# A change to a kernel

A Trainium2 kernel in raw Bass for eight cores. Each change is traced through the code before it is run; then its result is given, and at the end why.

## The inputs

From the reference program:

~~~python
D_MODEL = 1024
BATCH = 32
SEQ = 256
DEPTH = 2
DEC_BATCH = 2
DEC_SEQ = 4096
PAST_LEN = 256
GRID_W = 64
N_MIXERS = 2
N_ATTN_LAYERS = (DEPTH + N_MIXERS - 1) // N_MIXERS
N_CONV_LAYERS = DEPTH // N_MIXERS
HEAD_DIM = 64
N_HEADS = D_MODEL // HEAD_DIM
N_KV_HEADS = 4
GROUP = N_HEADS // N_KV_HEADS
WINDOW = 128
BLOCK = 128
ROPE_THETA = 10000.0
CONV_WIDTH = 31
CONV_PAD = (CONV_WIDTH - 1) // 2
D_FF = 4 * D_MODEL
N_MOD = 6
DN_ALPHA = (2.0 * DEPTH) ** 0.25
DN_BETA = (8.0 * DEPTH) ** -0.25
LN_EPS = 1e-5
NEG_INF = -1e30
ATTN_SCALE = HEAD_DIM ** -0.5
def setup_inputs(seed: int = 0) -> dict:
    key = jax.random.key(seed)
    ks = jax.random.split(key, 32)
    f32 = jnp.float32
    D = D_MODEL
    nrm = lambda k, shape, s: jax.random.normal(k, shape, f32) * s
    w_q_k = nrm(ks[0], (N_ATTN_LAYERS, D, (N_HEADS + N_KV_HEADS) * HEAD_DIM), D ** -0.5)
    w_v = nrm(ks[1], (N_ATTN_LAYERS, D, N_KV_HEADS * HEAD_DIM), DN_BETA * D ** -0.5)
    return {
        "x_prompt": nrm(ks[2], (BATCH, SEQ, D), 1.0),
        "x_sample": nrm(ks[3], (DEC_BATCH, DEC_SEQ, D), 1.0),
        "cache_k": nrm(ks[4], (DEC_BATCH, N_ATTN_LAYERS, PAST_LEN, N_KV_HEADS, HEAD_DIM), 1.0),
        "cache_v": nrm(ks[5], (DEC_BATCH, N_ATTN_LAYERS, PAST_LEN, N_KV_HEADS, HEAD_DIM), DN_BETA),
        "c": nrm(ks[6], (DEC_BATCH, D), 1.0),
        "c_ctx": nrm(ks[7], (D,), 1.0),
        "ada_w": nrm(ks[8], (DEPTH, D, N_MOD * D), 0.5 * D ** -0.5),
        "ada_b": nrm(ks[9], (DEPTH, N_MOD * D), 0.02),
        "attn_w_qkv": jnp.concatenate([w_q_k, w_v], axis=-1),
        "attn_w_o": nrm(ks[10], (N_ATTN_LAYERS, D, D), DN_BETA * D ** -0.5),
        "attn_sink": nrm(ks[11], (N_ATTN_LAYERS, N_HEADS), 0.5),
        "conv_pw1_w": nrm(ks[12], (N_CONV_LAYERS, D, 2 * D), D ** -0.5),
        "conv_pw1_b": nrm(ks[13], (N_CONV_LAYERS, 2 * D), 0.02),
        "conv_dw_w": nrm(ks[14], (N_CONV_LAYERS, CONV_WIDTH, D), CONV_WIDTH ** -0.5),
        "conv_dw_b": nrm(ks[15], (N_CONV_LAYERS, D), 0.02),
        "conv_norm_g": 1.0 + nrm(ks[16], (N_CONV_LAYERS, D), 0.02),
        "conv_norm_b": nrm(ks[17], (N_CONV_LAYERS, D), 0.02),
        "conv_pw2_w": nrm(ks[18], (N_CONV_LAYERS, D, D), DN_BETA * D ** -0.5),
        "conv_pw2_b": nrm(ks[19], (N_CONV_LAYERS, D), 0.02),
        "ln1_g": 1.0 + nrm(ks[20], (DEPTH, D), 0.02),
        "ln1_b": nrm(ks[21], (DEPTH, D), 0.02),
        "mlp_w1": nrm(ks[22], (DEPTH, D, D_FF), D ** -0.5),
        "mlp_b1": nrm(ks[23], (DEPTH, D_FF), 0.02),
        "mlp_w2": nrm(ks[24], (DEPTH, D_FF, D), DN_BETA * D_FF ** -0.5),
        "mlp_b2": nrm(ks[25], (DEPTH, D), 0.02),
        "ln2_g": 1.0 + nrm(ks[26], (DEPTH, D), 0.02),
        "ln2_b": nrm(ks[27], (DEPTH, D), 0.02),
    }
~~~

## The kernel

This version passes the check below. Parts that the changes do not touch are left out, as marked.

~~~python
import numpy as np
import concourse.bass as bass
import concourse.mybir as mybir
from concourse.bass_utils import run_bass_kernel_spmd
F32 = mybir.dt.float32
BF16 = mybir.dt.bfloat16
AF = mybir.ActivationFunctionType
ALU = mybir.AluOpType
DTSZ = {F32: 4, BF16: 2}
D = 1024
ALPHA = 4.0 ** 0.25
EPS = 1e-5
SCALE = 0.125
VEC_SPECS = [("ada_b0", 48), ("ada_b1", 48), ("ln1_g0", 8), ("ln1_b0", 8), ("ln2_g0", 8), ("ln2_b0", 8),
             ("ln1_g1", 8), ("ln1_b1", 8), ("ln2_g1", 8), ("ln2_b1", 8), ("b1_0", 32), ("b1_1", 32),
             ("b2_0", 8), ("b2_1", 8), ("pw1_b", 16), ("dw_b", 8), ("cn_g", 8), ("cn_b", 8),
             ("pw2_b", 8), ("es", 8), ("valid", 2)]
VOFF = {}
_o = 0
for _n, _c in VEC_SPECS:
    VOFF[_n] = _o
    _o += _c
NVEC = _o
PIECES = ([f"ada{l}_{j}{h}" for l in range(2) for j in range(6) for h in "ab"] + ["kv", "wqa", "wqb", "woa", "wob"] +
          [f"w{i}_{l}_{f}{h}" for l in range(2) for i in (1, 2) for f in range(4) for h in "ab"] +
          ["pvala", "pvalb", "pgatea", "pgateb", "dg0", "dg1", "pw2a", "pw2b"])
PIDX = {n: i for i, n in enumerate(PIECES)}
class Signal:
    def __init__(self, nc, name, known):
        self.name, self.sem, self.known = name, nc.alloc_semaphore(name), known
        self.count, self.values = 0, {}
    def on(self, event, by=1):
        assert event not in self.values, (self.name, event)
        self.count += by
        self.values[event] = self.count
        return self.sem, by
    def at(self, event):
        return self.known[event] if self.known is not None else 1
class After:
    def __init__(self, engine):
        self.engine, self.passed = engine, {}
    def wait_ge(self, signal, event):
        value = signal.at(event)
        if self.passed.get(signal.name, 0) < value:
            self.passed[signal.name] = value
            self.engine.wait_ge(signal.sem, value)
class Banks:
    def __init__(self, known):
        self.freed, self.known, self.values = [()] * 8, known, {}
    def fill(self, pe_after, bank, group, *freed_by):
        for signal, event in self.freed[bank]:
            pe_after.wait_ge(signal, event)
        assert group not in self.values, group
        self.freed[bank] = freed_by
        self.values[group] = bank
        return bank
    def of(self, group):
        return self.known[group] if self.known is not None else 0
TILES = [[(0, 512), (512, 512)], [(0, 352), (352, 352), (704, 352)]]
OWN0 = [0, 16]
OWN = [[(0, 512), (512, 512)], [(16, 512), (528, 512)]]
NTOK = [1024, 1056]
SEGS = [[(s * 256, 256, s * 286 + 15) for s in range(4)], [(0, 1056, 0)]]
UCOLS = [4 * 286, 1056]
QBLOCKS = [(1, 0, 16, 112)] + [(n + 2, 16 + n * 128, 128, 0) for n in range(8)] + [(10, 1040, 16, 0)]
SWAP16 = [(i + 16) % 32 for i in range(32)]
def tiles(s, stage):
    return (OWN if stage in ("pw2", "mlp1") else TILES)[s]
def attn_units(s):
    out = []
    if s == 0:
        for jp in range(2):
            for b in range(8):
                out.append((len(out), jp, [("blk", b // 2 * 2), ("blk", b // 2 * 2 + 1)], b * 128, 128, [None, None], 0))
    else:
        for jp in range(2):
            for (e, qcol, nqw, mq0) in QBLOCKS:
                masks = [2 if e == 2 else 0, 3 if e == 9 else 1, None, None, None]
                out.append((len(out), jp, [("blk", e - 1), ("blk", e + 1), ("blk", e), ("ctx", 0), ("ctx", 1)], qcol, nqw, masks, mq0))
    return out
UNITS = [attn_units(0), attn_units(1)]
KEYS = [[(u[0], i) for u in UNITS[s] for i in range(len(u[2]))] for s in range(2)]
PT_SLOTS = 4
def glu_parts(s, a0, tw):
    out, x0 = [], a0
    while x0 < a0 + tw:
        for (c0, ln, u0) in SEGS[s]:
            if c0 <= x0 < c0 + ln:
                e = min(a0 + tw, c0 + ln)
                out.append((x0, e - x0, u0 + x0 - c0))
                x0 = e
                break
    return out
def hids(s, l, f, t, h):
    return [("hid", s, l, f, t, m) for m in range(4 * h, 4 * h + 4)]
def lins(s, stage, f, t, h):
    return [("lin", s, stage, f, t, m) for m in range(4 * h, 4 * h + 4)]
def linear(s, stage):
    return [x for t in range(len(tiles(s, stage))) for h in range(2) for x in lins(s, stage, 0, t, h)]
def mlp(s, l):
    nt = len(tiles(s, f"mlp{l}"))
    blocks = []
    for f in range(4):
        by_tile = [(t, h) for t in range(nt) for h in range(2)]
        by_half = [(t, h) for h in range(2) for t in range(nt)]
        o = [x for t, h in (by_tile if f == 0 else by_half) for x in hids(s, l, f, t, h)]
        o += [x for t, h in (by_tile if f == 3 else by_half) for x in lins(s, f"mlp{l}", f, t, h)]
        blocks.append(o)
    return blocks
def glu(s):
    return [("glu", s, t, m) for h in range(2) for t in range(len(TILES[s])) for m in range(4 * h, 4 * h + 4)]
def attn(s, first, per):
    plan, n = [], len(KEYS[s])
# ... lines 114 to 124 left out
def norm(key, first, r1, r2, lag=2):
    plan = [(first + c * r1, ("sq", key, c)) for c in range(8)]
    plan += [(first + c * r1 + lag, ("st", key, c)) for c in range(8)]
    end = first + 7 * r1 + lag
    plan += [(end + 1, ("var", key)), (end + 2, ("rstd", key))]
    plan += [(end + 3 + p * 2 * r2, ("nrm", key, p)) for p in range(4)]
    return plan
def merge(main, *plans):
    todo = sorted((x for p in plans for x in p), key=lambda x: x[0])
    out, i = [], 0
    for n, step in enumerate(main):
        while i < len(todo) and todo[i][0] <= n:
            out.append(todo[i][1])
            i += 1
        out.append(step)
    return out + [x for _, x in todo[i:]]
def after(main, step):
    return main.index(step) + 1
def conv_part(s, work, lead, gap, span, start):
    main, plan, at = [], [], 0
    def other(n):
        nonlocal at
        main.extend(work[at:at + n])
        at += n
    other(lead)
    for o in range(2):
        main.append(("tap", s, o, 0))
        other(gap)
        main.append(("tap", s, o, 1))
        plan += norm((s, "cn", o), start + len(main) + 1, 1, 1.2 if s == 0 else 1)
        other(span)
    return main, plan, work[at:]
def schedule():
    o = [("sec", "A")]
    o += [("ada", 0, j, h) for j in range(2) for h in range(2)] + [("coef0", 0), ("coef0", 1)]
# ... lines 160 to 166 left out
    main = [("rk", "halo", m) for m in range(2)] + [("v", 1, b) for b in (0, 1, 10, 11)]
# ... lines 168 to 173 left out
    main = linear(0, "wo") + [("rq", t, m) for t in range(3) for m in range(4, 8)] + [("idle",)] * 8 + b0[0] + b0[1] + b0[2]
# ... lines 175 to 178 left out
    c0, b1 = mlp(1, 0), mlp(0, 1)
    main = linear(1, "wo") + b0[3] + c0[0]
    plans = [norm((1, "wo", t), after(main, ("lin", 1, "wo", 0, t, 7)) + 1, 1, 1) for t in range(3)]
    x = after(main, ("lin", 0, "mlp0", 3, 0, 7)) + 2
    plans += [norm((0, "mlp0", 0), x, 1, 1.3), norm((0, "mlp0", 1), x + 12, 1, 1.3)]
    x = after(main, ("hid", 1, 0, 0, 0, 0))
    plans += [[(x + 4 * i, ("ada", 1, 3 + i // 2, i % 2)) for i in range(6)] + [(x + 30, ("coef", 3, 0)), (x + 30, ("coef", 3, 1))]]
    main += glu(0)
    part, plan, rest = conv_part(0, c0[1] + c0[2] + c0[3], 12, 3, 33, len(main))
    main += part
    main += linear(0, "pw2")
    plans += [plan] + [norm((0, "pw2", t), after(main, ("lin", 0, "pw2", 0, t, 7)) + 1 + 6 * t, 1, 1.3) for t in range(2)]
    main += rest
    x = after(main, ("lin", 1, "mlp0", 3, 0, 7)) + 1
    main += b1[0]
    plans += [norm((1, "mlp0", t), x + 10 * t, 1, 1) for t in range(3)]
    main += glu(1)
    part, plan, rest = conv_part(1, b1[1] + b1[2] + b1[3], 8, 2, 23, len(main))
    main += part
    main += linear(1, "pw2")
    plans += [plan] + [norm((1, "pw2", t), after(main, ("lin", 1, "pw2", 0, t, 7)) + 1 + 6 * t, 1, 1) for t in range(2)]
    main += rest
    c1 = mlp(1, 1)
    x = after(main, ("lin", 0, "mlp1", 3, 0, 7)) + 1
# ... lines 203 to 206 left out
def pieces_of(step):
    kind = step[0]
    if kind == "ada":
        return [f"ada{step[1]}_{step[2]}{'ab'[step[3]]}"]
    if kind in ("k", "v", "rk"):
        return ["kv"]
    if kind in ("q", "rq"):
        return ["wq" + "ab"[step[-1] // 4]]
    if kind == "hid":
        _, s, l, f, t, m = step
        return [f"w1_{l}_{f}{'ab'[m // 4]}.{s}"]
    if kind == "lin":
        _, s, stage, f, t, m = step
        name = f"w2_{stage[3]}_{f}" if stage[:3] == "mlp" else stage
        return [f"{name}{'ab'[m // 4]}.{s}"]
    if kind == "glu":
        return [f"pgate{'ab'[step[3] // 4]}.{step[1]}", f"pval{'ab'[step[3] // 4]}.{step[1]}"]
    if kind == "tap":
        return [f"dg{step[3]}.{step[1]}"]
    return []
SLOTS = 5
def place_pieces(steps):
    order, last = [], {}
    for n, step in enumerate(steps):
# ... lines 231 to 234 left out
    free, slot, before, loads = [(-1, i, None) for i in range(SLOTS)], {}, {}, {}
# ... lines 236 to 238 left out
        slot[p], before[p] = i, prev
# ... lines 240 to 242 left out
    for n, step in enumerate(steps):
# ... lines 244 to 246 left out
STEPS, SLOT, BEFORE, LAST_USE = place_pieces(schedule())
def build_program(known=None):
    nc = bass.Bass("TRN2", target_bir_lowering=False)
    dI = lambda n, s: nc.dram_tensor(n, s, F32, kind="ExternalInput").ap()
    dO = lambda n, s: nc.dram_tensor(n, s, F32, kind="ExternalOutput").ap()
    W = dI("W", [len(PIECES), 128, 8, 512])
# ... lines 253 to 260 left out
    masks_d = dI("masks", [128, 4, 128])
# ... lines 262 to 265 left out
    def sb(name, shape, dtype):
        return nc.alloc_sbuf_tensor(name, [128] + shape, dtype).ap()
    VEC = sb("VEC", [NVEC], F32)
    MODS = sb("MODS", [2, 48, 2], F32)
    COEF = sb("COEF", [4, 2, 5, 8], F32)
    CTMP = sb("CTMP", [8], F32)
    EPSC = sb("EPSC", [2], F32)
    CIN = sb("CIN", [8, 2], F32)
    SILUC = sb("SILUC", [8, 2], BF16)
    MEANW = sb("MEANW", [128], BF16)
    ONES = sb("ONES", [64], BF16)
    MASKS = sb("MASKS", [4, 128], BF16)
    RING = [sb(f"RING{i}", [8, 512], BF16) for i in range(SLOTS)]
    RP = sb("RP", [8, 1024], F32)
    H = [sb("HP", [8, 1024], BF16), sb("HS", [8, 1056], BF16)]
    RS_BYTES, X_BYTES = 8 * 1056 * 4, 64 * 1024
    ARENA = sb("ARENA", [(RS_BYTES + X_BYTES) // 4], F32)
    ps = nc.alloc_psum_tensor("ps", [128, 8, 512], F32).ap()
    def view(at, shape, dtype):
        cnt = int(np.prod(shape))
        assert at % 4 == 0 and at + cnt * DTSZ[dtype] <= RS_BYTES + X_BYTES, at
        ap = ARENA[:, at // 4:(at + cnt * DTSZ[dtype] + 3) // 4]
        if dtype != F32:
            ap = ap.bitcast(dtype)[:, 0:cnt]
        if len(shape) > 1:
            names = " ".join(f"d{i}" for i in range(len(shape)))
            ap = ap.rearrange(f"p ({names}) -> p {names}", **{f"d{i}": n for i, n in enumerate(shape)})
        return ap
    R = [RP, view(0, [8, 1056], F32)]
    X0 = RS_BYTES
    Q = [view(X0 + 32768, [8, 1024], BF16), view(0, [8, 1056], BF16)]
    KT = [view(X0 + 24576, [2, 1024], BF16), view(16896, [2, 1536], BF16)]
    VA = [view(X0 + 28672, [8, 4, 64], BF16), view(23040, [12, 4, 64], BF16)]
    KC, VC = view(29184, [2, 256], BF16), view(30208, [2, 4, 64], BF16)
    XH = view(X0, [8, 512], F32)
    PT = view(X0, [PT_SLOTS, 1024], BF16)
    DEN = view(X0 + 8192, [2, 512], F32)
    RT = view(X0 + 12288, [2, 512], F32)
    HT = [view(X0 + 12288 + i * 2048, [512], F32) for i in range(3)]
    UP = [view(X0, [8, UCOLS[s]], BF16) for s in range(2)]
    HH = view(X0 + 16384, [8, 512], BF16)
    KOUT, VOUT = view(X0 + 49152, [2, 1024], F32), view(X0 + 57344, [8, 256], F32)
    ROPE = view(X0 + 49152, [2, 1536], F32)
    ACC = view(X0 + 49152, [8, 512], F32)
    ZB = [view(X0 + 18432 + i * 1024, [512], BF16) for i in range(4)]
    ZQ = [view(X0 + 22528 + i * 1024, [512], BF16) for i in range(4)]
    SG = [view(X0 + 18432 + i * 2048, [512], F32) for i in range(2)]
    RSTD = [view(X0 + 26624 + i * 2048, [512], F32) for i in range(2)]
    HID = [view(X0 + 30720, [8, NTOK[s]], BF16) for s in range(2)]
    def vcol(name, i=0):
        o = VOFF[name] + i
        return VEC[:, o:o + 1]
    def vrange(name, n):
        return VEC[:, VOFF[name]:VOFF[name] + n]
    def cf(sub, cond, k, c):
        return COEF[:, sub, cond, k, c:c + 1]
    def z_of(key, c):
        s, stage, t = key
        if stage == "cn":
            return ACC[:, c, :]
        a0, tw = tiles(s, stage)[t]
        return R[s][:, c, a0:a0 + tw]
    def width(key):
        return 512 if key[1] == "cn" else tiles(key[0], key[1])[key[2]][1]
    NEXT = {"wo": ("mlp0", 1), "mlp0": ("pw1", 2), "pw2": ("mlp1", 3)}
    KEY_ORDER = [x[1] for x in STEPS if x[0] == "sq" and x[2] == 0]
    KEY_NO = {key: n for n, key in enumerate(KEY_ORDER)}
    CHUNKS = [(x[1], x[2]) for x in STEPS if x[0] == "sq"]
    CHUNK_NO = {x: n for n, x in enumerate(CHUNKS)}
    SC_ORDER = [(x[1], x[2]) for x in STEPS if x[0] == "sc"]
    SC_NO = {x: n for n, x in enumerate(SC_ORDER)}
    DEN_ORDER = [(x[1], x[2]) for x in STEPS if x[0] == "den"]
    HT_ORDER = [x for x in STEPS if x[0] == "hid" and x[1:3] == (0, 0)]
    HT_NO = {x: n for n, x in enumerate(HT_ORDER)}
    GLUS = [x for x in STEPS if x[0] == "glu"]
    GLU_NO = {x: n for n, x in enumerate(GLUS)}
    ROPES = [x for x in STEPS if x[0] in ("rk", "rq")]
    ROPE_NO = {x: n for n, x in enumerate(ROPES)}
    made = {}
    def signal(name):
        made[name] = Signal(nc, name, known[0][name] if known else None)
        return made[name]
    vec_in, cond_in, mask_in, rope_in = signal("vec_in"), signal("cond_in"), signal("mask_in"), signal("rope_in")
    w_in = [signal(f"w_in{i}") for i in range(SLOTS)]
    xp_in, xs_in = [signal(f"xp_in{t}") for t in range(2)], [signal(f"xs_in{t}") for t in range(3)]
    xr_in, xh_in, kc_in, vc_in = signal("xr_in"), signal("xh_in"), signal("kc_in"), signal("vc_in")
    k_out, v_out = signal("k_out"), signal("v_out")
    y_out = [signal(f"y_out{i}") for i in range(4)]
    const_set, silu_set, es_set = signal("const_set"), signal("silu_set"), signal("es_set")
    ada_mm, mods_set, coef_set = signal("ada_mm"), signal("mods_set"), signal("coef_set")
    prep_h, prep_r = signal("prep_h"), signal("prep_r")
    k_mm, v_mm, q_mm, rope_mm = signal("k_mm"), signal("v_mm"), signal("q_mm"), signal("rope_mm")
    k_set, v_set, q_set = signal("k_set"), signal("v_set"), signal("q_set")
    k_copy, v_copy = signal("k_copy"), signal("v_copy")
    rope_a, rope_b, rope_sin, rope_set = signal("rope_a"), signal("rope_b"), signal("rope_sin"), signal("rope_set")
    sc_mm, exp_set, masked, pv_mm = signal("sc_mm"), signal("exp_set"), signal("masked"), signal("pv_mm")
    den_set, den_ln, rec_set, ao_set = signal("den_set"), signal("den_ln"), signal("rec_set"), signal("ao_set")
    lin_mm, acc_set = signal("lin_mm"), signal("acc_set")
# ... lines 364 to 366 left out
    gate_mm, val_mm, gate_set, up_set, up_zero = signal("gate_mm"), signal("val_mm"), signal("gate_set"), signal("up_set"), signal("up_zero")
    tap_mm, conv_set, swish_set, fin_set = signal("tap_mm"), signal("conv_set"), signal("swish_set"), signal("fin_set")
    banks = Banks(known[1] if known else None)
    DONE = {"ada": ada_mm, "k": k_mm, "v": v_mm, "q": q_mm, "rk": rope_mm, "rq": rope_mm, "lin": lin_mm, "hid": hid_mm,
            "glu": val_mm, "tap": tap_mm}
    def square_by_dve(step):
        _, s, l, f, t, m = step
        return s == 0 and l == 0
    def hid_ready(step):
        return (hid_d if square_by_dve(step) else hid_a), step
    def pe_program(pe):
        q = After(pe)
        n = {"lin": 0, "st": 0, "po": 0}
        pool = {"A": {"lin": list(range(8)), "po": [], "st": []},
                "B": {"lin": [4, 5], "po": [(2, 3), (6, 7)], "st": []},
                "C": {"lin": [4, 5], "po": [(2, 3)], "st": [(6, 7)]},
                "C2": {"lin": [4, 5], "po": [(2, 3), (6, 7)], "st": []},
                "D": {"lin": [0, 1, 2, 3], "po": [], "st": [(4, 5), (6, 7)]}}
        section = pool["A"]
        def bank(kind):
            n[kind] += 1
            return section[kind][n[kind] % len(section[kind])]
        def weights(p):
            q.wait_ge(w_in[SLOT[p]], p)
            return RING[SLOT[p]]
        for step in STEPS:
            kind = step[0]
            if kind == "sec":
                section = pool[step[1]]
            elif kind == "ada":
                _, l, j, h = step
                slot = weights(pieces_of(step)[0])
                q.wait_ge(silu_set, "silu")
                b = banks.fill(q, bank("lin"), step, (mods_set, step))
                for m in range(4):
                    for kc in range(8):
                        for g in range(4):
                            i = pe.matmul(ps[32 * g:32 * g + 32, b, 2 * m:2 * m + 2], slot[:, kc, m * 128 + 32 * g:m * 128 + 32 * g + 32], SILUC[:, kc, :], start=kc == 0, stop=kc == 7)
                i.then_inc(*ada_mm.on(step))
            elif kind == "k":
                _, s, t, m = step
                a0, tw = TILES[0][t]
                slot = weights("kv")
                b = banks.fill(q, bank("lin"), step, (k_set, step), (k_copy, step))
                for kc in range(8):
                    q.wait_ge(prep_h, (0, "qkv", t, kc))
                    i = pe.matmul(ps[:, b, 0:tw], slot[:, kc, m * 128:(m + 1) * 128], H[0][:, kc, a0:a0 + tw], start=kc == 0, stop=kc == 7)
                i.then_inc(*k_mm.on(step))
# ... lines 415 to 432 left out
            elif kind == "q":
# ... lines 434 to 437 left out
                for kc in range(8):
                    q.wait_ge(prep_h, (0, "qkv", t, kc))
                    i = pe.matmul(ps[:, b, 0:tw], slot[:, kc, m % 4 * 128:(m % 4 + 1) * 128], H[0][:, kc, a0:a0 + tw], start=kc == 0, stop=kc == 7)
                i.then_inc(*q_mm.on(step))
            elif kind in ("rk", "rq"):
# ... lines 443 to 446 left out
                for kc in range(8):
                    q.wait_ge(prep_h, ("halo", kc) if t == "halo" else (1, "qkv", t, kc))
                    i = pe.matmul(ps[:, b, 0:tw], slot[:, kc, m % 4 * 128:(m % 4 + 1) * 128], src[:, kc, a0:a0 + tw], start=kc == 0, stop=kc == 7)
                i.then_inc(*rope_mm.on(step))
# ... lines 451 to 468 left out
            elif kind == "pv":
# ... lines 470 to 491 left out
                for half in range(2):
                    mm = pe.matmul(ps[64 * half:64 * half + 64, den_bank, 0:4 * nqw], ONES, p_ap[:, half, :], start=i == 0, stop=i == len(keys) - 1)
                mm.then_inc(*pv_mm.on(step))
            elif kind == "lin":
                _, s, stage, f, t, m = step
# ... lines 497 to 501 left out
                for kc in range(8):
                    if stage == "wo":
                        q.wait_ge(ao_set, (s, len(UNITS[s]) - 1))
                    elif stage == "pw2":
                        q.wait_ge(swish_set, (s, t, kc))
                    else:
                        q.wait_ge(*hid_ready(("hid", s, int(stage[3]), f, t, kc)))
                    i = pe.matmul(ps[:, b, 0:tw], slot[:, kc, m % 4 * 128:(m % 4 + 1) * 128], src[:, kc, c0:c0 + tw], start=kc == 0, stop=kc == 7)
                i.then_inc(*lin_mm.on(step))
            elif kind == "hid":
# ... lines 512 to 515 left out
                for kc in range(8):
                    q.wait_ge(prep_h, (s, f"mlp{l}", t, kc))
                    i = pe.matmul(ps[:, b, 0:tw], slot[:, kc, m % 4 * 128:(m % 4 + 1) * 128], H[s][:, kc, a0:a0 + tw], start=kc == 0, stop=kc == 7)
                i.then_inc(*hid_mm.on(step))
            elif kind == "st":
# ... lines 521 to 528 left out
                q.wait_ge(ln_sq, key + (c,))
                pe.matmul(ps[:, st_banks[1], 0:tw], MEANW, ZQ[no][:, 0:tw], start=c == 0, stop=c == 7).then_inc(*ln_mm.on(key + (c,)))
            elif kind == "glu":
                _, s, t, m = step
                a0, tw = TILES[s][t]
                for what, p in zip(("gate", "val"), pieces_of(step)):
                    slot = weights(p)
                    b = banks.fill(q, bank("lin"), (what,) + step, (gate_set, step) if what == "gate" else (up_set, step))
                    for kc in range(8):
                        q.wait_ge(prep_h, (s, "pw1", t, kc))
                        i = pe.matmul(ps[:, b, 0:tw], slot[:, kc, m % 4 * 128:(m % 4 + 1) * 128], H[s][:, kc, a0:a0 + tw], start=kc == 0, stop=kc == 7)
                    i.then_inc(*(gate_mm if what == "gate" else val_mm).on(step))
            elif kind == "tap":
                _, s, o, g = step
                slot = weights(f"dg{g}.{s}").rearrange("p c n -> p (c n)")
                q.wait_ge(up_set, ("glu", s, len(TILES[s]) - 1, 7))
                if s == 1:
                    q.wait_ge(up_set, "edges")
                for i in range(4):
                    banks.fill(q, i, step + (i,), (conv_set, (s, o, 4 * g + i)))
                for w in range(31):
                    for i in range(4):
                        rows = slice(32 * i, 32 * i + 32)
                        for j in range(4):
                            if s == 0:
                                src = UP[0][rows, g * 4 + j, :].rearrange("p (s u) -> p s u", u=286)[:, 2 * o:2 * o + 2, w:w + 256]
                            else:
                                src = UP[1][rows, g * 4 + j, 1 + o * 512 + w:1 + o * 512 + w + 512]
                            mm = pe.matmul(ps[32 * j:32 * j + 32, i, 0:512], slot[rows, w * 128 + 32 * j:w * 128 + 32 * j + 32], src, start=w == 0, stop=w == 30)
                mm.then_inc(*tap_mm.on(step))
    def act_program(act):
        q = After(act)
        q.wait_ge(cond_in, "c")
        act.activation(SILUC, CIN, AF.Silu).then_inc(*silu_set.on("silu"))
        q.wait_ge(vec_in, "vec")
        act.activation(vrange("es", 8), vrange("es", 8), AF.Exp).then_inc(*es_set.on("es"))
        q.wait_ge(const_set, "meanw")
        for step in STEPS:
            kind = step[0]
            if kind == "prep0":
# ... lines 569 to 572 left out
                for c in range(8):
                    act.activation(H[s][:, c, a0:a0 + tw], R[s][:, c, a0:a0 + tw], AF.Identity, bias=cf(0, s, 1, c), scale=cf(0, s, 0, c)).then_inc(*prep_h.on((s, "qkv", t, c)))
            elif kind == "preph":
                q.wait_ge(xh_in, "x")
                for c in range(8):
                    act.activation(HH[:, c, :], XH[:, c, :], AF.Identity, bias=cf(0, 1, 1, c), scale=cf(0, 1, 0, c)).then_inc(*prep_h.on(("halo", c)))
            elif kind == "k":
                _, s, t, m = step
                a0, tw = TILES[0][t]
                q.wait_ge(k_mm, step)
                act.activation(KT[0][:, m, a0:a0 + tw], ps[:, banks.of(step), 0:tw], AF.Copy).then_inc(*k_set.on(step))
            elif kind == "v":
                _, s, blk = step
                q.wait_ge(v_mm, step)
                act.activation(VA[s][:, blk, :, :], ps[:, banks.of(step), 0:256].rearrange("p (j d) -> p j d", j=4), AF.Copy).then_inc(*v_set.on(step))
            elif kind == "sc":
                _, s, k = step
# ... lines 590 to 592 left out
                if no >= PT_SLOTS:
                    q.wait_ge(pv_mm, ("pv",) + SC_ORDER[no - PT_SLOTS])
                act.activation(PT[:, no % PT_SLOTS, 0:8 * nqw].rearrange("p (j n) -> p j n", j=2), ps[:, 0:2, 0:4 * nqw], AF.Exp, scale=SCALE).then_inc(*exp_set.on(step))
            elif kind == "den":
                _, s, u = step
                den = DEN[:, u % 2, 0:4 * UNITS[s][u][4]]
                q.wait_ge(den_set, (s, u))
                act.activation(den, den, AF.Ln).then_inc(*den_ln.on((s, u)))
                q.wait_ge(den_ln, (s, u))
                act.activation(den, den, AF.Exp, scale=-1.0).then_inc(*rec_set.on((s, u)))
            elif kind == "hid":
                _, s, l, f, t, m = step
# ... lines 605 to 634 left out
            elif kind == "rstd":
                key = step[1]
                rstd = RSTD[KEY_NO[key] % 2][:, 0:width(key)]
                q.wait_ge(ln_var, key)
                act.activation(rstd, rstd, AF.Ln, bias=EPSC[:, 1:2] if key[1] == "wo" else EPSC[:, 0:1]).then_inc(*ln_lg.on(key))
                q.wait_ge(ln_lg, key)
                act.activation(rstd, rstd, AF.Exp, scale=-0.5).then_inc(*ln_rstd.on(key))
            elif kind == "nrm":
                _, key, p = step
                s, stage, t = key
                for c in (2 * p, 2 * p + 1):
                    z = z_of(key, c)
                    q.wait_ge(ln_out, key + (c,))
                    if stage == "cn":
                        h0 = OWN0[s] + t * 512
                        act.activation(H[s][:, c, h0:h0 + 512], z, AF.Silu, bias=vcol("cn_b", c), scale=vcol("cn_g", c)).then_inc(*swish_set.on((s, t, c)))
                    elif stage == "mlp1":
                        act.activation(z, z, AF.Identity, bias=vcol("ln2_b1", c), scale=vcol("ln2_g1", c)).then_inc(*fin_set.on(key + (c,)))
                    else:
                        stage2, sub = NEXT[stage]
                        a0, tw = tiles(s, stage)[t]
                        q.wait_ge(coef_set, ("coef", sub, s))
                        act.activation(H[s][:, c, a0:a0 + tw], z, AF.Identity, bias=cf(sub, s, 1, c), scale=cf(sub, s, 0, c)).then_inc(*prep_h.on((s, stage2, t, c)))
            elif kind == "glu":
                _, s, t, m = step
# ... lines 660 to 662 left out
                no = GLU_NO[step]
                q.wait_ge(ln_mm, (s, "mlp0", len(TILES[s]) - 1, 7))
                if no >= 2:
                    q.wait_ge(up_set, GLUS[no - 2])
                act.activation(SG[no % 2][:, 0:tw], ps[:, b, 0:tw], AF.Sigmoid, bias=vcol("pw1_b", 8 + m)).then_inc(*gate_set.on(step))
    def z_written(key, c):
        s, stage, t = key
        if stage == "cn":
            return conv_set, (s, t, c)
        return acc_set, ("lin", s, stage, 3 if stage[:3] == "mlp" else 0, t, c)
    def dve_program(dve):
# ... lines 674 to 680 left out
        for step in STEPS:
            kind = step[0]
            if kind == "ada":
                _, l, j, h = step
                o, c = j * 8 + h * 4, VOFF[f"ada_b{l}"] + j * 8 + h * 4
                q.wait_ge(ada_mm, step)
                dve.tensor_tensor(MODS[:, l, o:o + 4, :], ps[:, banks.of(step), 0:8].rearrange("p (m k) -> p m k", m=4),
                                  VEC[:, c:c + 4].unsqueeze(2).to_broadcast([128, 4, 2]), ALU.add).then_inc(*mods_set.on(step))
            elif kind == "coef0":
                cond = step[1]
                q.wait_ge(mods_set, ("ada", 0, 1, 1))
                dve.tensor_scalar(COEF[:, 0, cond, 0, :], MODS[:, 0, 8:16, cond], 1.0, None, ALU.add).then_inc(*coef_set.on(step + (0,)))
                dve.tensor_copy(COEF[:, 0, cond, 1, :], MODS[:, 0, 0:8, cond]).then_inc(*coef_set.on(step))
            elif kind == "gate0":
                cond = step[1]
                q.wait_ge(mods_set, ("ada", 0, 2, 1))
                dve.tensor_scalar(COEF[:, 0, cond, 4, :], MODS[:, 0, 16:24, cond], 1.0 / ALPHA, None, ALU.mult).then_inc(*coef_set.on(step))
            elif kind == "coef":
                _, sub, cond = step
                l, j0 = sub // 2, sub % 2 * 3
                g, b, bias = {1: ("ln1_g0", "ln1_b0", "b2_0"), 2: ("ln2_g0", "ln2_b0", "pw2_b"), 3: ("ln1_g1", "ln1_b1", "b2_1")}[sub]
                C = lambda k: COEF[:, sub, cond, k, :]
                mod = lambda j: MODS[:, l, (j0 + j) * 8:(j0 + j + 1) * 8, cond]
                q.wait_ge(mods_set, ("ada", l, j0 + 2, 1))
                if coef_last:
                    q.wait_ge(coef_set, coef_last[-1])
                coef_last.append(step)
                dve.tensor_scalar(CTMP, mod(1), 1.0, None, ALU.add).then_inc(*coef_set.on(step + (0,)))
                dve.tensor_scalar(C(2), vrange(g, 8), ALPHA, None, ALU.mult).then_inc(*coef_set.on(step + (1,)))
                dve.tensor_tensor(C(3), mod(2), vrange(bias, 8), ALU.mult).then_inc(*coef_set.on(step + (2,)))
                dve.tensor_copy(C(4), mod(2)).then_inc(*coef_set.on(step + (3,)))
# ... lines 712 to 714 left out
                q.wait_ge(coef_set, step + (2,))
                dve.scalar_tensor_tensor(C(3), vrange(b, 8), ALPHA, C(3), ALU.mult, ALU.add).then_inc(*coef_set.on(step + (6,)))
                q.wait_ge(coef_set, step + (5,))
                dve.tensor_tensor(C(1), C(1), mod(0), ALU.add).then_inc(*coef_set.on(step))
            elif kind == "k":
                _, s, t, m = step
                a0, tw = TILES[0][t]
                q.wait_ge(k_set, step)
                dve.tensor_copy(KOUT[:, m, a0:a0 + tw], ps[:, banks.of(step), 0:tw]).then_inc(*k_copy.on(step))
            elif kind == "v" and step[1] == 0:
                q.wait_ge(v_set, step)
                dve.tensor_copy(VOUT[:, step[2], :], ps[:, banks.of(step), 0:256]).then_inc(*v_copy.on(step))
            elif kind == "q":
                _, s, t, m = step
                a0, tw = TILES[0][t]
                q.wait_ge(q_mm, step)
                dve.tensor_copy(Q[0][:, m, a0:a0 + tw], ps[:, banks.of(step), 0:tw]).then_inc(*q_set.on(step))
            elif kind in ("rk", "rq"):
                _, t, m = step
# ... lines 734 to 764 left out
                dve.tensor_tensor(H[s][:, 4 * jp:4 * jp + 4, qcol:qcol + nqw], ps[:, banks.of(("po", s, u)), 0:4 * nqw].rearrange("p (g q) -> p g q", g=4),
                                  DEN[:, u % 2, 0:4 * nqw].rearrange("p (g q) -> p g q", g=4), ALU.mult).then_inc(*ao_set.on((s, u)))
            elif kind == "hid" and square_by_dve(step):
# ... lines 768 to 771 left out
                dve.scalar_tensor_tensor(HID[0][:, m, a0:a0 + tw], ps[:, b, 0:tw], vcol(f"b1_{l}", f * 8 + m), HT[HT_NO[step] % 3][:, 0:tw],
                                         ALU.add, ALU.mult).then_inc(*hid_d.on(step))
            elif kind == "lin":
                _, s, stage, f, t, m = step
# ... lines 776 to 779 left out
                if f > 0:
                    q.wait_ge(acc_set, ("lin", s, stage, f - 1, t, m))
                elif stage == "wo":
                    q.wait_ge(coef_set, ("gate0", s))
                    if s == 1:
                        q.wait_ge(xr_in, "x")
                elif stage == "pw2":
                    q.wait_ge(prep_r, (s, "pw1", len(TILES[s]) - 1, 7))
                else:
                    q.wait_ge(prep_r, (s, stage, t, m))
                dve.scalar_tensor_tensor(r, ps[:, banks.of(step), 0:tw], cf(sub, s, 4, m), r, ALU.mult, ALU.add).then_inc(*acc_set.on(step))
            elif kind == "var":
                key = step[1]
                tw = width(key)
                rstd = RSTD[KEY_NO[key] % 2][:, 0:tw]
                q.wait_ge(ln_msq, key)
                dve.tensor_tensor(rstd, ps[:, banks.of(("ln2", key)), 0:tw], rstd, ALU.subtract).then_inc(*ln_var.on(key))
            elif kind == "nrm":
                _, key, p = step
# ... lines 799 to 808 left out
            elif kind == "glu":
                _, s, t, m = step
                a0, tw = TILES[s][t]
                if t == 0 and m == 0:
                    if s == 0:
                        q.wait_ge(pv_mm, ("pv", 1, len(KEYS[1]) - 1))
                        q.wait_ge(rope_set, ROPES[-1])
                        q.wait_ge(ao_set, (1, len(UNITS[1]) - 1))
                        q.wait_ge(hid_d, HT_ORDER[-1])
                    else:
                        q.wait_ge(tap_mm, ("tap", 0, 1, 1))
                    dve.memset(UP[s], 0.0).then_inc(*up_zero.on(s))
                    q.wait_ge(up_zero, s)
                gate, val = SG[GLU_NO[step] % 2][:, 0:tw], ps[:, banks.of(("val",) + step), 0:tw]
                q.wait_ge(gate_set, step)
                q.wait_ge(val_mm, step)
                for (x0, ln, u0) in glu_parts(s, a0, tw):
                    i = dve.scalar_tensor_tensor(UP[s][:, m, u0:u0 + ln], val[:, x0 - a0:x0 - a0 + ln], vcol("pw1_b", m), gate[:, x0 - a0:x0 - a0 + ln], ALU.add, ALU.mult)
                    if x0 + ln < a0 + tw:
                        i.then_inc(*up_set.on(step + (x0,)))
                i.then_inc(*up_set.on(step))
                if s == 1 and t == 2 and m == 7:
                    q.wait_ge(up_set, step)
                    dve.tensor_scalar(UP[1][:, :, 0:16], UP[1][:, :, 0:16], vcol("valid", 0), None, ALU.mult).then_inc(*up_set.on("edge0"))
                    dve.tensor_scalar(UP[1][:, :, 1040:1056], UP[1][:, :, 1040:1056], vcol("valid", 1), None, ALU.mult).then_inc(*up_set.on("edges"))
            elif kind == "tap":
                _, s, o, g = step
                q.wait_ge(tap_mm, step)
                if o == 0:
                    q.wait_ge(rope_set, ROPES[-1])
                else:
                    q.wait_ge(swish_set, (s, 0, 7))
                for i in range(4):
                    c = g * 4 + i
                    dve.tensor_scalar(ACC[:, c, :], ps[:, banks.of(step + (i,)), 0:512], vcol("dw_b", c), None, ALU.add).then_inc(*conv_set.on((s, o, c)))
    def pool_program(pool):
        q = After(pool)
        for step in STEPS:
            kind = step[0]
            if kind == "load":
                p = step[1]
                if BEFORE[p] is not None:
                    last = LAST_USE[BEFORE[p]]
                    q.wait_ge(DONE[last[0]], last)
                pool.dma_start(out=RING[SLOT[p]], in_=W[PIDX[p.split(".")[0]]]).then_inc(*w_in[SLOT[p]].on(p, 16))
            elif kind == "preph":
                pool.dma_start(out=MASKS, in_=masks_d).then_inc(*mask_in.on("masks", 16))
                q.wait_ge(prep_h, (1, "qkv", 2, 7))
                pool.dma_start(out=KC, in_=kctx_d).then_inc(*kc_in.on("kc", 16))
                pool.dma_start(out=VC, in_=vctx_d).then_inc(*vc_in.on("vc", 16))
            elif kind in ("rk", "rq"):
                _, t, m = step
                if t == "halo":
                    sin = ROPE[:, 1, :].rearrange("p (a n) -> p a n", n=256)[:, 0:6:5, :]
                    t1, t2 = (RT[:, i, :].rearrange("p (a n) -> p a n", n=256) for i in range(2))
                    dst = KT[1][:, m, :].rearrange("p (a n) -> p a n", n=256)[:, 0:6:5, :]
                else:
                    a0, tw = TILES[1][t]
                    sin, t1, t2 = ROPE[:, 1, 240 + a0:240 + a0 + tw], RT[:, 0, 0:tw], RT[:, 1, 0:tw]
                    dst = KT[1][:, m, 240 + a0:240 + a0 + tw] if kind == "rk" else Q[1][:, m, a0:a0 + tw]
                q.wait_ge(prep_h, (1, "qkv", 2, 7))
                q.wait_ge(rope_b, step)
                pool.tensor_tensor(t2, t2, sin, ALU.mult).then_inc(*rope_sin.on(step))
                q.wait_ge(rope_sin, step)
                pool.tensor_tensor(dst, t1, t2, ALU.add).then_inc(*rope_set.on(step))
            elif kind == "sc":
                _, s, k = step
                u, i = KEYS[s][k]
                _, jp, keys, qcol, nqw, masks, mq0 = UNITS[s][u]
                if masks[i] is not None:
                    p_ap = PT[:, SC_NO[(s, k)] % PT_SLOTS, 0:8 * nqw].rearrange("p (g q) -> p g q", g=8)
                    q.wait_ge(mask_in, "masks")
                    q.wait_ge(exp_set, step)
                    pool.tensor_tensor(p_ap, p_ap, MASKS[:, masks[i], mq0:mq0 + nqw].unsqueeze(1).to_broadcast([128, 8, nqw]), ALU.mult).then_inc(*masked.on(step))
            elif kind == "sq":
                _, key, c = step
                tw, no = width(key), CHUNK_NO[(key, c)]
                q.wait_ge(*z_written(key, c))
                if no >= 4:
                    q.wait_ge(ln_mm, CHUNKS[no - 4][0] + (CHUNKS[no - 4][1],))
                pool.tensor_copy(ZB[no % 4][:, 0:tw], z_of(key, c)).then_inc(*ln_cp.on(key + (c,)))
            elif kind == "nrm" and step[1][1] in NEXT:
                _, key, p = step
                s, stage, t = key
                stage2, sub = NEXT[stage]
                for c in (2 * p, 2 * p + 1):
                    z = z_of(key, c)
                    q.wait_ge(prep_h, (s, stage2, t, c))
                    pool.tensor_scalar(z, z, cf(sub, s, 2, c), cf(sub, s, 3, c), ALU.mult, ALU.add).then_inc(*prep_r.on((s, stage2, t, c)))
    def sp_program(sp):
        q = After(sp)
        sp.dma_start(out=VEC, in_=vecs_d).then_inc(*vec_in.on("vec", 16))
        sp.dma_start(out=CIN, in_=cT).then_inc(*cond_in.on("c", 16))
        for t, (a0, tw) in enumerate(TILES[0]):
            sp.dma_start(out=RP[:, :, a0:a0 + tw], in_=xP[:, :, a0:a0 + tw]).then_inc(*xp_in[t].on("x", 16))
# ... lines 904 to 930 left out
def _fm(v):
    v = np.asarray(v, np.float32).reshape(-1, 128)
    return np.ascontiguousarray(v.T)
def _wput(out, name, w):
    for i, h in enumerate("ab"):
        out[PIDX[name + h]] = w[:, i * 512:(i + 1) * 512].reshape(8, 128, 512).transpose(1, 0, 2)
def gather_core(r):
    k = r["kP"].reshape(2, 64, 2, 1024).transpose(3, 2, 0, 1).reshape(4, 256, 4, 64)
    return k, r["vP"].transpose(1, 0, 2).reshape(4, 256, 4, 64)
_NC_CACHE = {}
# ... lines 941 to 970 left out
    def put(name, arr):
        arr = np.asarray(arr, np.float32)
        vec[:, VOFF[name]:VOFF[name] + arr.shape[1]] = arr
# ... lines 974 to 991 left out
    for core in range(8):
        b, s0 = core // 4, (core % 4) * 1024
        xp = x_prompt[4 * core:4 * core + 4].reshape(1024, 8, 128).transpose(2, 1, 0)
        def tok(lo, hi):
            out = np.zeros((hi - lo, 1024), np.float32)
            a, e = max(lo, 0), min(hi, 4096)
            out[a - lo:e - lo] = x_sample[b, a:e]
            return out
# ... lines 1000 to 1030 left out
    for core in range(8):
# ... lines 1032 to 1038 left out
~~~

## The check

Each version is built for the chip and then run in the instruction-level simulator with its race detector on. The run must end, and the outputs must be finite and agree with the reference within bounds. A version can fail by a data race, a semaphore race, a deadlock, NaN or inf, wrong values, a read of memory that it has not written, or a refusal by the build. The simulator fills memory that was never written with NaN and refuses most reads of bytes that still belong to an earlier tile.

## Change 1, to the kernel above

~~~diff
--- before.py
+++ after.py
@@ -81,6 +81,7 @@
 UNITS = [attn_units(0), attn_units(1)]
 KEYS = [[(u[0], i) for u in UNITS[s] for i in range(len(u[2]))] for s in range(2)]
 PT_SLOTS = 4
+TAP_PARTS = [range(6 * i, 6 * i + 6 if i < 4 else 31) for i in range(5)]
 def glu_parts(s, a0, tw):
     out, x0 = [], a0
     while x0 < a0 + tw:
@@ -148,9 +149,10 @@
         at += n
     other(lead)
     for o in range(2):
-        main.append(("tap", s, o, 0))
-        other(gap)
-        main.append(("tap", s, o, 1))
+        for g in range(2):
+            for part in range(5):
+                main.append(("tap", s, o, g, part))
+                other(gap)
         plan += norm((s, "cn", o), start + len(main) + 1, 1, 1.2 if s == 0 else 1)
         other(span)
     return main, plan, work[at:]
@@ -184,7 +186,7 @@
     x = after(main, ("hid", 1, 0, 0, 0, 0))
     plans += [[(x + 4 * i, ("ada", 1, 3 + i // 2, i % 2)) for i in range(6)] + [(x + 30, ("coef", 3, 0)), (x + 30, ("coef", 3, 1))]]
     main += glu(0)
-    part, plan, rest = conv_part(0, c0[1] + c0[2] + c0[3], 12, 3, 33, len(main))
+    part, plan, rest = conv_part(0, c0[1] + c0[2] + c0[3], 12, 1, 23, len(main))
     main += part
     main += linear(0, "pw2")
     plans += [plan] + [norm((0, "pw2", t), after(main, ("lin", 0, "pw2", 0, t, 7)) + 1 + 6 * t, 1, 1.3) for t in range(2)]
@@ -193,7 +195,7 @@
     main += b1[0]
     plans += [norm((1, "mlp0", t), x + 10 * t, 1, 1) for t in range(3)]
     main += glu(1)
-    part, plan, rest = conv_part(1, b1[1] + b1[2] + b1[3], 8, 2, 23, len(main))
+    part, plan, rest = conv_part(1, b1[1] + b1[2] + b1[3], 8, 1, 13, len(main))
     main += part
     main += linear(1, "pw2")
     plans += [plan] + [norm((1, "pw2", t), after(main, ("lin", 1, "pw2", 0, t, 7)) + 1 + 6 * t, 1, 1) for t in range(2)]
@@ -271,10 +273,9 @@
     CTMP = sb("CTMP", [8], F32)
     EPSC = sb("EPSC", [2], F32)
     CIN = sb("CIN", [8, 2], F32)
-    SILUC = sb("SILUC", [8, 2], BF16)
+    SILUC = sb("SILUC", [8, 128], BF16)
     MEANW = sb("MEANW", [128], BF16)
     ONES = sb("ONES", [64], BF16)
-    MASKS = sb("MASKS", [4, 128], BF16)
     RING = [sb(f"RING{i}", [8, 512], BF16) for i in range(SLOTS)]
     RP = sb("RP", [8, 1024], F32)
     H = [sb("HP", [8, 1024], BF16), sb("HS", [8, 1056], BF16)]
@@ -307,10 +308,12 @@
     KOUT, VOUT = view(X0 + 49152, [2, 1024], F32), view(X0 + 57344, [8, 256], F32)
     ROPE = view(X0 + 49152, [2, 1536], F32)
     ACC = view(X0 + 49152, [8, 512], F32)
+    ADAT = view(X0 + 63488, [16, 32], F32)
     ZB = [view(X0 + 18432 + i * 1024, [512], BF16) for i in range(4)]
     ZQ = [view(X0 + 22528 + i * 1024, [512], BF16) for i in range(4)]
     SG = [view(X0 + 18432 + i * 2048, [512], F32) for i in range(2)]
     RSTD = [view(X0 + 26624 + i * 2048, [512], F32) for i in range(2)]
+    MASKS = view(X0 + 47616, [4, 128], BF16)
     HID = [view(X0 + 30720, [8, NTOK[s]], BF16) for s in range(2)]
     def vcol(name, i=0):
         o = VOFF[name] + i
@@ -339,6 +342,7 @@
     HT_NO = {x: n for n, x in enumerate(HT_ORDER)}
     GLUS = [x for x in STEPS if x[0] == "glu"]
     GLU_NO = {x: n for n, x in enumerate(GLUS)}
+    ADAS = [x for x in STEPS if x[0] == "ada"]
     ROPES = [x for x in STEPS if x[0] in ("rk", "rq")]
     ROPE_NO = {x: n for n, x in enumerate(ROPES)}
     made = {}
@@ -354,6 +358,7 @@
     const_set, silu_set, es_set = signal("const_set"), signal("silu_set"), signal("es_set")
     ada_mm, mods_set, coef_set = signal("ada_mm"), signal("mods_set"), signal("coef_set")
     prep_h, prep_r = signal("prep_h"), signal("prep_r")
+    ada_turned = signal("ada_turned")
     k_mm, v_mm, q_mm, rope_mm = signal("k_mm"), signal("v_mm"), signal("q_mm"), signal("rope_mm")
     k_set, v_set, q_set = signal("k_set"), signal("v_set"), signal("q_set")
     k_copy, v_copy = signal("k_copy"), signal("v_copy")
@@ -397,11 +402,9 @@
                 _, l, j, h = step
                 slot = weights(pieces_of(step)[0])
                 q.wait_ge(silu_set, "silu")
-                b = banks.fill(q, bank("lin"), step, (mods_set, step))
-                for m in range(4):
-                    for kc in range(8):
-                        for g in range(4):
-                            i = pe.matmul(ps[32 * g:32 * g + 32, b, 2 * m:2 * m + 2], slot[:, kc, m * 128 + 32 * g:m * 128 + 32 * g + 32], SILUC[:, kc, :], start=kc == 0, stop=kc == 7)
+                b = banks.fill(q, bank("lin"), step, (ada_turned, step))
+                for kc in range(8):
+                    i = pe.matmul(ps[:, b, :], SILUC[:, kc, :], slot[:, kc, :], start=kc == 0, stop=kc == 7)
                 i.then_inc(*ada_mm.on(step))
             elif kind == "k":
                 _, s, t, m = step
@@ -539,14 +542,15 @@
                         i = pe.matmul(ps[:, b, 0:tw], slot[:, kc, m % 4 * 128:(m % 4 + 1) * 128], H[s][:, kc, a0:a0 + tw], start=kc == 0, stop=kc == 7)
                     i.then_inc(*(gate_mm if what == "gate" else val_mm).on(step))
             elif kind == "tap":
-                _, s, o, g = step
+                _, s, o, g, part = step
                 slot = weights(f"dg{g}.{s}").rearrange("p c n -> p (c n)")
                 q.wait_ge(up_set, ("glu", s, len(TILES[s]) - 1, 7))
                 if s == 1:
                     q.wait_ge(up_set, "edges")
-                for i in range(4):
-                    banks.fill(q, i, step + (i,), (conv_set, (s, o, 4 * g + i)))
-                for w in range(31):
+                if part == 0:
+                    for i in range(4):
+                        banks.fill(q, i, ("tap", s, o, g, i), (conv_set, (s, o, 4 * g + i)))
+                for w in TAP_PARTS[part]:
                     for i in range(4):
                         rows = slice(32 * i, 32 * i + 32)
                         for j in range(4):
@@ -559,7 +563,7 @@
     def act_program(act):
         q = After(act)
         q.wait_ge(cond_in, "c")
-        act.activation(SILUC, CIN, AF.Silu).then_inc(*silu_set.on("silu"))
+        act.activation(SILUC.rearrange("p c (a k) -> p c a k", k=2), CIN.unsqueeze(2).to_broadcast([128, 8, 64, 2]), AF.Silu).then_inc(*silu_set.on("silu"))
         q.wait_ge(vec_in, "vec")
         act.activation(vrange("es", 8), vrange("es", 8), AF.Exp).then_inc(*es_set.on("es"))
         q.wait_ge(const_set, "meanw")
@@ -684,8 +688,18 @@
                 _, l, j, h = step
                 o, c = j * 8 + h * 4, VOFF[f"ada_b{l}"] + j * 8 + h * 4
                 q.wait_ge(ada_mm, step)
-                dve.tensor_tensor(MODS[:, l, o:o + 4, :], ps[:, banks.of(step), 0:8].rearrange("p (m k) -> p m k", m=4),
-                                  VEC[:, c:c + 4].unsqueeze(2).to_broadcast([128, 4, 2]), ALU.add).then_inc(*mods_set.on(step))
+                if step != ADAS[0]:
+                    q.wait_ge(mods_set, ADAS[ADAS.index(step) - 1])
+                if (l, j, h) == (0, 2, 0):
+                    q.wait_ge(v_out, "v")
+                dve.transpose(ADAT.rearrange("p b k -> p (b k)"), ps[:, banks.of(step), :]).then_inc(*ada_turned.on(step))
+                q.wait_ge(ada_turned, step)
+                for g in range(4):
+                    rows = slice(32 * g, 32 * g + 32)
+                    i = dve.tensor_tensor(MODS[rows, l, o:o + 4, :], ADAT[rows, g:16:4, 0:2], VEC[rows, c:c + 4].unsqueeze(2).to_broadcast([32, 4, 2]), ALU.add)
+                    if g < 3:
+                        i.then_inc(*mods_set.on(step + (g,)))
+                i.then_inc(*mods_set.on(step))
             elif kind == "coef0":
                 cond = step[1]
                 q.wait_ge(mods_set, ("ada", 0, 1, 1))
@@ -816,9 +830,12 @@
                         q.wait_ge(ao_set, (1, len(UNITS[1]) - 1))
                         q.wait_ge(hid_d, HT_ORDER[-1])
                     else:
-                        q.wait_ge(tap_mm, ("tap", 0, 1, 1))
-                    dve.memset(UP[s], 0.0).then_inc(*up_zero.on(s))
-                    q.wait_ge(up_zero, s)
+                        q.wait_ge(tap_mm, ("tap", 0, 1, 1, 4))
+                    if s == 0:
+                        pads = UP[0].rearrange("p c (s u) -> p c s u", u=286)
+                        dve.memset(pads[:, :, :, 0:15], 0.0).then_inc(*up_zero.on("left"))
+                        dve.memset(pads[:, :, :, 271:286], 0.0).then_inc(*up_zero.on("right"))
+                        q.wait_ge(up_zero, "right")
                 gate, val = SG[GLU_NO[step] % 2][:, 0:tw], ps[:, banks.of(("val",) + step), 0:tw]
                 q.wait_ge(gate_set, step)
                 q.wait_ge(val_mm, step)
@@ -831,8 +848,8 @@
                     q.wait_ge(up_set, step)
                     dve.tensor_scalar(UP[1][:, :, 0:16], UP[1][:, :, 0:16], vcol("valid", 0), None, ALU.mult).then_inc(*up_set.on("edge0"))
                     dve.tensor_scalar(UP[1][:, :, 1040:1056], UP[1][:, :, 1040:1056], vcol("valid", 1), None, ALU.mult).then_inc(*up_set.on("edges"))
-            elif kind == "tap":
-                _, s, o, g = step
+            elif kind == "tap" and step[4] == 4:
+                _, s, o, g, part = step
                 q.wait_ge(tap_mm, step)
                 if o == 0:
                     q.wait_ge(rope_set, ROPES[-1])
@@ -840,7 +857,7 @@
                     q.wait_ge(swish_set, (s, 0, 7))
                 for i in range(4):
                     c = g * 4 + i
-                    dve.tensor_scalar(ACC[:, c, :], ps[:, banks.of(step + (i,)), 0:512], vcol("dw_b", c), None, ALU.add).then_inc(*conv_set.on((s, o, c)))
+                    dve.tensor_scalar(ACC[:, c, :], ps[:, banks.of(("tap", s, o, g, i)), 0:512], vcol("dw_b", c), None, ALU.add).then_inc(*conv_set.on((s, o, c)))
     def pool_program(pool):
         q = After(pool)
         for step in STEPS:
~~~

### Trace

1. Hunks in order.
 - `TAP_PARTS`: five ranges, 0–5, 6–11, 12–17, 18–23, 24–30.
 - `conv_part`: each tap step becomes five, with `other(gap)` after each; the callers' gap and span change.
 - `SILUC` grows to [8,128]; the dedicated `MASKS` buffer goes.
 - `ADAT` appears at X0+63488; `MASKS` becomes a view at X0+47616.
 - New `ADAS` and signal `ada_turned`.
 - PE `ada`: 8 matmuls of 512 columns; the bank is freed by `ada_turned`.
 - PE `tap`: fills banks 0–3 only at part 0.
 - ACT: broadcast Silu.
 - DVE `ada`: transpose, then four adds per quadrant.
 - DVE `glu`: the full memset of `UP` becomes pad memsets for s=0 only.
 - DVE `tap`: evacuates at part 4.

2. `ada` values. `SILUC` column a*2+k holds condition k, so PSUM row p holds condition p%2 and column n holds output n. 32×32 block transposes give ADAT[32g+i, b, k] = ps[32g+k, 32b+i]. `ADAT[rows, g:16:4, 0:2]` takes b = g, g+4, g+8, g+12, that is outputs 128m+32g+i, for conditions 0 and 1. That is the old layout of `MODS`. The matmul output is 512 fp32, exactly one bank, and all add operands start in the same quadrant. The values agree.

3. `ADAT` reuse. Does the next transpose overwrite it before the adds have read it? `q.wait_ge(mods_set, ADAS[ADAS.index(step) - 1])` closes this: the previous step's last add carries that event. The first add waits on `ada_turned`.

4. `ADAT` against its neighbours. Bytes 63488–65536 are `VOUT` block 7 and the tail of `ACC`. `VOUT` comes after prep and `coef0`, which wait on `mods_set` of `("ada", 0, 1, 1)`. From (0,2,0) on, `q.wait_ge(v_out, "v")` covers the outgoing DMA; its producer is in left-out `sp_program`. ACC is written after `glu(0)`. The (1,3..5) ada steps are planned at x to x+20, and `coef` 3 waits for the last. `ROPE` ends at 61440. No fault is established here.

5. `UP` pads. UP[0] segments occupy 286s+15 to 286s+271, and the two memsets cover 0–15 and 271–286 of each segment. Tap reads reach w+256 ≤ 286. For UP[1], `glu` writes 0–1056, and taps read 1 to 1+512+30+512 = 1055. All bytes read are written. The waits before the s=0 memset remain, and the s=1 wait now names the last part. Clean.

6. Tap accumulation. `start=w == 0` occurs in part 0 and `stop=w == 30` in part 4, so banks 0–3 stay open over the parts. Each part signals `tap_mm` under its own name, and the DVE uses part 4. The names `("tap", s, o, g, i)` are used both in `fill` and in `of`. They agree.

7. What runs in the gaps? `other(1)` after part 0 inserts a `hid` or `lin`. If the section is "D", its lin pool is `[0, 1, 2, 3]`. Part 0 has set `freed[i]` to `(conv_set, (s, o, 4 * g + i))`. The gap step's `banks.fill` would wait for that event on PE. DVE raises it only after `tap_mm` of part 4, which PE issues later: a cycle. The section choice and the first lines of `hid` are left out, so "D" cannot be read directly. Of the printed pools, A, B and C2 have no `st` pair, while the norms here need one, leaving C or D. C reserves `po` for attention, already finished before `linear(1, "wo")`. D is therefore very probable, and with it a hang late in the run.

8. `MASKS` extent. [4,128] bf16 is 1024 bytes: X0+47616 to 48640. `HID[1]` is 8·1056·2 = 16896 bytes from 30720, ending at 47616, so it just clears. `ROPE` starts at 49152, clear. `Q[0]` is `view(X0 + 32768, [8, 1024], BF16)`: 16384 bytes, ending at 49152. MASKS lies inside it: offset 14848, chunk 7 starts at 14336, so the overlap is `Q[0][:, 7, 256:768]`.

9. Is that overlap in time closed? The DMA is the first pool instruction of step `preph`: `pool.dma_start(out=MASKS, in_=masks_d)`. The wait on `prep_h` `(1, "qkv", 2, 7)` comes after it and covers KC and VC only. Before it, pool's printed waits are those of `load` steps, on `DONE` of a ring slot's last matmul. None is on `q_set`, or on the score matmuls that read `Q[0]`. `q` in DVE writes `Q[0][:, m, a0:a0 + tw]` for chunk 7 in both token tiles, and waits only on `q_mm`. Its write is not ordered with the mask DMA.

10. Could `preph` lie after all of stream 0's attention, behind a useful load wait? `preph` produces the halo that `("rk", "halo", m)` reads, and that begins the `main` preceding `linear(0, "wo")`. Attention 0 must finish before that `wo`, and the section between, with linears in banks 4 and 5 and two `po` pairs, fits attention 0 merged with those rope steps. So `preph` probably precedes reads of `Q[0]` that are still to come. `mask_in` is waited on only by pool's masking multiply, which protects nothing in `Q[0]`. The page on DMA says the completion semaphore is the ordering an author has; here neither Q's writer nor its reader consults it. The exact placement is in left-out lines of `schedule`.

11. Effect. The DMA replaces queries of chunk 7 with mask values, or the DVE copy replaces the masks. Either way two engines touch the same bytes with nothing between them. The previous dedicated buffer needed no wait, and none was added with the move.

12. Weighing. Two serious faults stand: an unordered mask DMA inside `Q[0]`, early in the run, and a probable PE–DVE cycle at the first gap inside a tap, much later. The race is met first in simulated time, and its missing wait is visible in the printed pool code. The version is expected to fail with a data race over the `MASKS`/`Q[0]` bytes; the hang is the next most likely report.

Verdict before the run: it fails with a data race (chance of passing: 4 in 100).

### Result

The version failed with a data race.

~~~text
RaceCondition: Single-core race (core 0)
WRITE(ARENA) without proper synchronization with prior op WRITE(ARENA) that updates mask_in to 16, but this WRITE only waited on mask_in >= 0. The prior op is SDMA packets on SWDGE queue 0 (qPoolDynamic) engines 0,1,2,3,4,5,6,7,8,9,10,11,12,13,14,15 (#9 on engine 0).
Prior Instruction I-18818 :  PL DMACopy out=[dt.bfloat16@ARENA_set+40704:[[49664, 128], [1, 512]]] in=[dt.float32@masks_set:[[512, 128], [1, 512]]] queue=qPoolDynamic mode=Copy oob_is_err=True cce_op=AluOpType.bypass single_packet=False ant_dge_precooked=False  update:S[mask_in]+=16
Current Instruction I-16352 : DVE TensorCopy out=[dt.bfloat16@ARENA_set+40448:[[49664, 128], [1, 512]]] in=[dt.float32@ps_set+1024:[[4096, 128], [1, 512]]]  update:S[q_set]++1
~~~

## Trying a fix

Steps 8 and 9 found it: the DMA at +40704 fills `MASKS`, the DVE copy at +40448 writes `Q[0][:, 7, 0:512]`. The load can follow stream 0's last `pv`; the first masked `sc` supplies that place. Step 7's probable cycle needs banks outside 0 to 3.

~~~diff
--- before.py
+++ after.py
@@ -382,5 +382,5 @@
     def pe_program(pe):
         q = After(pe)
-        n = {"lin": 0, "st": 0, "po": 0}
+        n = {"lin": 0, "st": 0, "po": 0, "tap": False}
         pool = {"A": {"lin": list(range(8)), "po": [], "st": []},
                 "B": {"lin": [4, 5], "po": [(2, 3), (6, 7)], "st": []},
@@ -391,5 +391,6 @@
         def bank(kind):
             n[kind] += 1
-            return section[kind][n[kind] % len(section[kind])]
+            choices = [4, 5, 6, 7] if kind == "lin" and n["tap"] else section[kind]
+            return choices[n[kind] % len(choices)]
         def weights(p):
             q.wait_ge(w_in[SLOT[p]], p)
@@ -548,4 +549,5 @@
                 if s == 1:
                     q.wait_ge(up_set, "edges")
+                n["tap"] = part < 4
                 if part == 0:
                     for i in range(4):
@@ -870,5 +872,4 @@
                 pool.dma_start(out=RING[SLOT[p]], in_=W[PIDX[p.split(".")[0]]]).then_inc(*w_in[SLOT[p]].on(p, 16))
             elif kind == "preph":
-                pool.dma_start(out=MASKS, in_=masks_d).then_inc(*mask_in.on("masks", 16))
                 q.wait_ge(prep_h, (1, "qkv", 2, 7))
                 pool.dma_start(out=KC, in_=kctx_d).then_inc(*kc_in.on("kc", 16))
@@ -895,4 +896,7 @@
                 if masks[i] is not None:
                     p_ap = PT[:, SC_NO[(s, k)] % PT_SLOTS, 0:8 * nqw].rearrange("p (g q) -> p g q", g=8)
+                    if "masks" not in mask_in.values:
+                        q.wait_ge(pv_mm, ("pv", 0, len(KEYS[0]) - 1))
+                        pool.dma_start(out=MASKS, in_=masks_d).then_inc(*mask_in.on("masks", 16))
                     q.wait_ge(mask_in, "masks")
                     q.wait_ge(exp_set, step)
~~~

The wait on stream 0's last `pv` puts the mask DMA after every write and read of `Q[0]`; only stream 1 uses masks. Gap linears avoid the open tap banks, and by the printed plans no `st` group is open then: its last step falls at index 10 of a span of at least 13. The risks are a stream 1 `sc` placed before that `pv`, which is unlikely, and faults in left-out lines. Chance of passing: 80 in 100.

The patched version passed the check.

The run confirms that with both changes the version completes with agreeing values; it was not run on a chip. The mask DMA now truly follows stream 0's last `pv`, so the race is cured. What is given up is the early load: Pool now waits for it at the first masked `sc`. That this `pv` covers every read of `Q[0]` rests on left-out score lines. The `n["tap"]` change was not tested alone.

## Why change 1 failed

The rule that decides the case comes from the message: a DMA's write and an engine's write to the same bytes need synchronization between them, and nothing in the printed waits supplies it. In the original kernel the separate `MASKS` buffer was the protection, so the early DMA needed no wait.

A chip would be exposed too: the Trainium skill's page on DMA makes the completion semaphore the ordering an author has, and this DVE write did not wait for it. In the reported order, queries would overwrite masks (not run on a chip).

The trace in hindsight. The forecast was right. Step 9 decided it, and step 8 gave the overlap, 256:768, correctly.

Step 4 is false in "`VOUT` block 7": `ADAT` has 2048 bytes and each `VOUT` block 1024, so it covers blocks 6 and 7. The wait on `v_out` names no block, and the copy that raises it is in left-out lines. Step 1 is false in "four adds per quadrant": the loop over `g` issues one add per quadrant, four in all.

Step 10's placement of `preph`, and its claim about Q's reader, rested on left-out lines; the result confirms the writer only.

Step 7's hang was never shown by a run, and its section was inferred. The patched version removes the possibility by giving linears banks 4 to 7 while the taps are open, so its pass does not show whether the hang was real.

To carry over. When a dedicated buffer becomes a view into a shared arena, compute its byte range against every other view, then check that whatever fills it is ordered, directly or through other waits, after every earlier use of the overlapped bytes, and that every later write to those bytes is ordered after the view's last use.
